# A change to a kernel

A Trainium2 kernel in Tile for eight cores. Each change is traced through the code before it is run; then its result is given, and at the end why.

## The inputs

From the reference program:

~~~python
D_MODEL = 1024
BATCH = 1
SEQ = 512
DEPTH = 1
PLE_DIM = 256
D_CONV = 512
CONV_A_WIDTH = 3
N_HEADS = 4
HEAD_K = 128
HEAD_V = 128
D_DN_K = N_HEADS * HEAD_K
D_DN_V = N_HEADS * HEAD_V
CONV_DN_WIDTH = 3
CHUNK = 64
D_FF = 4 * D_MODEL
EPS = 1e-6
SPLITS = (D_CONV, D_CONV, D_CONV, 2 * D_DN_K + D_DN_V, D_DN_V,
          N_HEADS, N_HEADS, N_HEADS, N_HEADS, D_MODEL, D_MODEL)
D_IN_PROJ = sum(SPLITS)
kernel_name = "hybrid_gated_conv_deltanet_encoder_block"
_drawn_inputs = setup_float32
def setup_float32(seed: int = 0) -> dict:
    key = jax.random.key(0)
    ks = jax.random.split(key, 24)
    L = DEPTH
    f32 = jnp.float32
    def dense(k, fan_in, fan_out):
        return jax.random.normal(k, (L, fan_in, fan_out), f32) * fan_in ** -0.5
    def gain(k, n):
        return 1.0 + 0.02 * jax.random.normal(k, (L, n), f32)
    a_log_f = jnp.log(jax.random.uniform(ks[5], (L, N_HEADS), f32, 1.0, 16.0))
    a_log_b = jnp.log(jax.random.uniform(ks[6], (L, N_HEADS), f32, 1.0, 16.0))
    def dt_bias(k):
        u = jax.random.uniform(k, (L, N_HEADS), f32)
        dt = jnp.exp(u * (jnp.log(0.1) - jnp.log(0.001)) + jnp.log(0.001))
        return dt + jnp.log(-jnp.expm1(-dt))
    return {
        "x": jax.random.normal(ks[0], (BATCH, SEQ, D_MODEL), f32),
        "p": jax.random.normal(ks[1], (DEPTH, BATCH, SEQ, PLE_DIM), f32),
        "g_mix": gain(ks[2], D_MODEL),
        "w_in": dense(ks[3], D_MODEL, D_IN_PROJ),
        "conv_a": jax.random.normal(ks[4], (L, CONV_A_WIDTH, D_CONV), f32) * CONV_A_WIDTH ** -0.5,
        "conv_qkv": jax.random.normal(ks[7], (L, CONV_DN_WIDTH, 2 * D_DN_K + D_DN_V), f32) * CONV_DN_WIDTH ** -0.5,
        "a_log_f": a_log_f,
        "a_log_b": a_log_b,
        "dt_bias_f": dt_bias(ks[8]),
        "dt_bias_b": dt_bias(ks[9]),
        "g_dn_norm": gain(ks[10], HEAD_V),
        "w_a_out": dense(ks[11], D_CONV, D_MODEL),
        "w_dn_out": dense(ks[12], D_DN_V, D_MODEL),
        "w_o": dense(ks[13], D_MODEL, D_MODEL),
        "g_ffn": gain(ks[14], D_MODEL),
        "w_ff1": dense(ks[15], D_MODEL, D_FF),
        "w_ff2": dense(ks[16], D_FF, D_MODEL),
        "g_ple": gain(ks[17], D_MODEL),
        "w_ple_gate": dense(ks[18], D_MODEL, D_MODEL),
        "w_ple_proj": dense(ks[19], PLE_DIM, D_MODEL),
        "g_final": 1.0 + 0.02 * jax.random.normal(ks[20], (D_MODEL,), f32),
    }
def setup_float32(seed=0):
    import zlib
    import numpy as np
    out = dict(_drawn_inputs(seed))
    spreads = {}
    factors = {'g_mix': 2.929,
     'a_log_f': 24.317,
     'g_dn_norm': 35.199,
     'g_ffn': 13.674,
     'g_ple': 200.0,
     'g_final': 25.949,
     'dt_bias_f': 51.32,
     'w_ple_gate': 24.48,
     'p': 8.0,
     'w_ple_proj': 8.0}
    for name, (base, spread) in spreads.items():
        noise = np.random.default_rng([zlib.crc32(name.encode()), seed]).standard_normal(out[name].shape)
        drawn = base * np.exp(spread * noise) if base else spread * noise
        out[name] = __import__('jax').numpy.asarray(drawn.astype(out[name].dtype))
    for name, factor in factors.items():
        out[name] = (out[name] * factor).astype(out[name].dtype)
    return out
def setup_inputs():
    return {k: jnp.asarray(v).astype(jnp.bfloat16) for k, v in setup_float32(0).items()}
~~~

## The kernel

This version passes the check below. Parts that the changes do not touch are left out, as marked.

~~~python
import numpy as np
import ml_dtypes
import concourse.bass as bass
import concourse.tile as tile
from concourse import mybir
BF = mybir.dt.bfloat16
F32 = mybir.dt.float32
F16 = mybir.dt.float16
SYNC = mybir.DependencyInfo(mybir.DependencyClass.Sync, mybir.DependencyReason.DATA)
NOSYNC = mybir.DependencyInfo(mybir.DependencyClass.NoSync, mybir.DependencyReason.DATA)
ACT = mybir.ActivationFunctionType
ALU = mybir.AluOpType
GROUPS = [list(range(8))]
EPS = 1e-6
KEEP = 11
FILL = (500, 500, 0, 1800, 400, 450, 250, 400, 300, 300, 300)
def input_shard_spec():
    eight = ("core_a", "core_b", "hbm")
    return {
        "w_ff1": (None, None, eight),
        "w_ff2": (None, eight, None),
    }
# ... lines 23 to 25 left out
    ident = (j_ == i_).astype(np.float32)
# ... lines 27 to 30 left out
        same = (j_ // (2 * b)) == (i_ // (2 * b))
# ... lines 32 to 37 left out
def kernel(tc, ins, outs):
# ... lines 39 to 45 left out
    with ExitStack() as es:
        sb = es.enter_context(tc.sbuf_pool(name="sb", bufs=1))
        pp = es.enter_context(tc.psum_pool(name="pp", bufs=1))
        def T(name, shape, dt=BF):
            return sb.tile(shape, dt, name=name)
        def TT(name, shape, dt, tag, bufs):
            return sb.tile(shape, dt, name=name, tag=tag, bufs=bufs)
        def PS(shape, dt=F32, tag="ps"):
            return pp.tile(shape, dt, name=tag, tag=tag, bufs={"ps": 4, "pq": 2, "pf": 2}[tag])
        H_PIECES = 4
        F_PIECES = ((0, 1), (2, 3), (4, 5), (6,), (7,))
        rec_e = T("rec_e", [128, 8, 2, 32])
        rec_g = T("rec_g", [128, 8, 4, 32])
        rec_o = T("rec_o", [128, 8, 64])
        rec_h = [T(f"rec_h{i}", [128, 8, 2, 64]) for i in range(H_PIECES)]
        rec_f = [T(f"rec_f{i}", [128, 8, len(p), 64]) for i, p in enumerate(F_PIECES)]
# ... lines 62 to 67 left out
        def table(name, after=()):
            p = nc.scalar.preload_act_table_set(name)
            for a in after:
                tc.add_manual_dep(p.ins, a.ins.name, NOSYNC, reason="table order")
            def use(a):
                tc.add_manual_dep(a.ins, p.ins.name, NOSYNC, reason="table order")
                return a
            return use
        with tc.manual_schedule(engines={mybir.EngineType.SP}):
# ... lines 77 to 88 left out
            def keep_warm(n, width):
                for _ in range(n):
                    nc.tensor.matmul(ps_w[:, 0:width], lhsT=warm[:, 0:128], rhs=warm[:, 0:width], start=True, stop=True)
            tab_ln = table("natural_log_exp_and_others")
            x_all = TT("x_all", [128, 4, 1024], BF, "s_x", 1)
            x_sb = [x_all[:, n, :] for n in range(4)]
            for n in range(4):
                blk = n + dr * (3 - 2 * n)
                nc.sync.dma_start(out=x_sb[n], in_=ins["x"][0, bass.ds(blk * 128, 128), :])
            sc_row = T("sc_row", [1, 16])
            for q, nm in enumerate(("a_log_f", "a_log_b", "dt_bias_f", "dt_bias_b")):
                (nc.gpsimd if q < 2 else nc.scalar).dma_start(out=sc_row[:, 4 * q:4 * q + 4], in_=ins[nm][:, :])
            rows = T("rows", [64, 128])
            nc.vector.memset(rows[:], 0.0)
            nc.gpsimd.dma_start(out=rows[0:12, :], in_=ins["conv_a"][0].rearrange("j (k c) -> (j k) c", c=128))
            nc.gpsimd.dma_start(out=rows[32:40, :], in_=ins["g_ffn"][0].rearrange("(k c) -> k c", c=128))
            nc.gpsimd.dma_start(out=rows[40:48, :], in_=ins["g_ple"][0].rearrange("(k c) -> k c", c=128))
            nc.gpsimd.dma_start(out=rows[48:49, :], in_=ins["g_dn_norm"][:, :])
            wq = {}
            w_qkv = TT("w_qkv", [128, 3, 8, 128], BF, "s_q", 1)
            w_bxcz = TT("w_bxcz", [128, 4, 8, 128], BF, "s_b", 1)
            w_ab = T("w_ab", [128, 8, 16])
            cb = T("cb", [128, 10, 128])
            for i, (nm, off) in enumerate((("k", 2048), ("q", 1536), ("v", 2560))):
                wq[nm] = w_qkv[:, i]
                nc.sync.dma_start(out=wq[nm], in_=w_in[:, :, bass.ds(off + hd * 128, 128)])
                if i == 0:
                    nc.sync.dma_start(out=w_ab[:], in_=w_in[:, :, 3584:3600])
                    nc.sync.dma_start(out=cb[:], in_=t_bf[:])
            for i, (nm, off) in enumerate((("b", 0), ("x", 1024), ("c", 512), ("z", 3072))):
                wq[nm] = w_bxcz[:, i]
                nc.sync.dma_start(out=wq[nm], in_=w_in[:, :, bass.ds(off + hd * 128, 128)])
            wg = {}
            w_gate2 = TT("w_gate2", [128, 2, 8, 256], BF, "s_g", 1)
            for i, (nm, off) in enumerate((("ga", 3600), ("gd", 4624))):
                wg[nm] = w_gate2[:, i]
                nc.sync.dma_start(out=wg[nm], in_=w_in[:, :, bass.ds(off + hd * 256, 256)])
            w_a = T("w_a", [128, 4, 1024])
            nc.sync.dma_start(out=w_a[:], in_=ins["w_a_out"][0].rearrange("(k p) c -> p k c", p=128))
            w_d = T("w_d", [128, 4, 1024])
            nc.sync.dma_start(out=w_d[:], in_=ins["w_dn_out"][0].rearrange("(k p) c -> p k c", p=128))
            x_own = T("x_own", [64, 1024])
            p_own = T("p_own", [64, 256])
            for s in range(2):
                st = pid * 32 if s == 0 else 480 - pid * 32
                nc.sync.dma_start(out=x_own[32 * s:32 * s + 32, :], in_=ins["x"][0, bass.ds(st, 32), :])
                nc.sync.dma_start(out=p_own[32 * s:32 * s + 32, :], in_=ins["p"][0, 0, bass.ds(st, 32), :])
            gf = T("gf", [128, 512])
            for s in range(2):
                src = ins["g_final"][512 * s:512 * s + 512]
                nc.sync.dma_start(out=gf[64 * s:64 * s + 64, :], in_=src.unsqueeze(0).to_broadcast([64, 512]))
            w_o = T("w_o", [128, 8, 1024])
            nc.sync.dma_start(out=w_o[:], in_=ins["w_o"][0].rearrange("(k p) c -> p k c", p=128))
        ident = cp[:, 0, :]
        perm = T("perm", [128, 128], F16)
        nc.vector.tensor_copy(perm[:], cp[:, bass.ds(dr, 1), :].rearrange("p o c -> p (o c)"))
        incl, low = cb[:, 0, :], cb[:, 1, :]
        fold_f = T("fold_f", [128, 128], F32)
        nc.gpsimd.tensor_copy(fold_f[:], cb[:, 2, :])
        ones_b = T("ones_b", [128, 128])
        nc.vector.memset(ones_b[:], 1.0)
        one_t = T("one_t", [128, 1], F32)
        nc.vector.memset(one_t[:], 1.0)
        half = T("half", [128, 8], F32)
        nc.vector.memset(half[:, 0:4], 0.5)
        nc.vector.memset(half[:, 4:8], -0.5)
        eps_t = T("eps_t", [128, 1], F32)
        nc.vector.memset(eps_t[:], EPS)
        xT = TT("xT", [128, 8, 512], F16, "s_xT", 1)
        ssq = T("ssq", [128, 4], F32)
        lnx = T("lnx", [128, 4], F32)
# ... lines 160 to 162 left out
        def stat(n):
            junk = TT(f"junk{n}", [128, 1024], BF, "f2k", 6)
            if n % 2 == 0:
                nc.scalar.activation(junk[:], x_sb[n], ACT.Square, accum_out=ssq[:, n:n + 1])
            else:
                nc.vector.scalar_tensor_tensor(out=junk[:], in0=x_sb[n], scalar=1.0, in1=x_sb[n],
                                               op0=ALU.mult, op1=ALU.mult, accum_out=ssq[:, n:n + 1])
        def normalize(hf):
            hs = slice(2 * hf, 2 * hf + 2)
            tab_ln(nc.scalar.activation(lnx[:, hs], ssq[:, hs], ACT.Ln, scale=1.0 / 1024, bias=eps_t[:]))
            ln_exp.append(tab_ln(nc.scalar.activation(rx[:, hs], lnx[:, hs], ACT.Exp, scale=-0.5)))
            for n in (2 * hf, 2 * hf + 1):
                if hf == 0:
                    nc.scalar.activation(perm_n[:, n, :], perm[:], ACT.Copy, scale=rx[:, n:n + 1])
                else:
                    nc.vector.tensor_scalar(out=perm_n[:, n, :], in0=perm[:], scalar1=rx[:, n:n + 1], scalar2=None, op0=ALU.mult)
        def transposes(hf):
            for k in range(8):
                ps = PS([128, 256], tag=("ps", "pf")[k % 2])
                for n in range(2):
                    nc.tensor.matmul(ps[:, 128 * n:128 * n + 128], lhsT=x_sb[2 * hf + n][:, 128 * k:128 * k + 128],
                                     rhs=perm_n[:, 2 * hf + n, :], start=True, stop=True)
                dst = xT[:, k, 256 * hf:256 * hf + 256]
                if k in ((1, 3, 5, 7) if hf == 0 else (1, 3, 5)):
                    ln_exp.append(nc.scalar.activation(dst, ps[:], ACT.Copy, scale=gm[:, k:k + 1]))
                else:
                    nc.vector.tensor_scalar(out=dst, in0=ps[:], scalar1=gm[:, k:k + 1], scalar2=None, op0=ALU.mult)
        pe_order = tc.manual_schedule(engines={mybir.EngineType.PE})
        pe_order.__enter__()
        keep_warm(6, 512)
        ps = PS([128, 36], BF)
# ... lines 194 to 209 left out
        ps = PS([128, 8], BF)
        nc.tensor.transpose(ps[:], rows0[:], ident[0:8, 0:8])
        nc.vector.tensor_copy(gm[:], ps[:])
        ps = PS([128, 16])
# ... lines 214 to 228 left out
        tab_sp = table("softplus", ln_exp)
        def split(name, src, n, rows=128):
            hi = T(name + "_hi", [rows, n])
            nc.vector.tensor_copy(hi[:], src)
            lo = T(name + "_lo", [rows, n])
            nc.vector.tensor_tensor(lo[:], src, hi[:], ALU.subtract)
            return hi, lo
        ps = PS([128, 64], BF, tag="pq")
# ... lines 237 to 239 left out
        g_ffn, g_ple, g_dn = pc[:, 32:40], pc[:, 40:48], pc[:, 48:49]
# ... lines 241 to 248 left out
        def fill(ns):
            while ns > 0 and jobs:
                try:
                    ns -= next(jobs[0])
                except StopIteration:
                    jobs.pop(0)
        def finish(job):
            while job in jobs:
                fill(1)
        def matmuls(shape, tag, calls, done, dt=F32):
            ps = PS(shape, dt, tag=tag)
            todo = calls(ps)
            for i, (cols, kw) in enumerate(todo):
                nc.tensor.matmul(**kw)
                if i == len(todo) - 1:
                    done(ps)
                yield cols * 0.52
        def proj(w, lo, hi, tag, done):
            return matmuls([128, hi - lo], tag, lambda ps: [
                (hi - lo, dict(out=ps[:], lhsT=w[:, k, :], rhs=xT[:, k, lo:hi], start=(k == 0), stop=(k == 7))) for k in range(8)], done)
        def run(job):
            for _ in job:
                pass
# ... lines 272 to 279 left out
        def conv_silu(nm, t, lo, hi, tag, name, bufs):
            def done(ps):
                th = TT(f"th_{nm}", [128, hi - lo], F32, name, bufs)
                exp_tanh.append(tab_exp(nc.scalar.activation(th[:], ps[:], ACT.Tanh)))
                nc.vector.scalar_tensor_tensor(out=act[nm][:, lo:hi], in0=th[:], scalar=1.0, in1=ps[:], op0=ALU.add, op1=ALU.mult)
            return matmuls([128, hi - lo], tag, lambda ps: [
                (hi - lo, dict(out=ps[:], lhsT=diag[:, t, j, :], rhs=pre[nm][:, lo + j:hi + j], start=(j == 0), stop=(j == 2))) for j in range(3)], done)
# ... lines 287 to 312 left out
        def evac(nm):
            def done(ps):
                nc.scalar.activation(pre[nm][:, 1:513], ps[:], ACT.Copy)
            return done
# ... lines 317 to 325 left out
        ps = PS([128, 12], tag="pq")
# ... lines 327 to 331 left out
        ps = PS([128, 512], tag="pq")
# ... lines 333 to 341 left out
        NT = T("NT", [128, 4, 128], F16)
        nm_all = TT("nm_all", [128, 7, 4, 128], F16, "big", 1)
        nm = [nm_all[:, l] for l in range(7)]
        P, X = [None, None], [None, None]
# ... lines 346 to 385 left out
        qt = T("qt", [128, 512])
        def flip(src, n0, done):
            return matmuls([128, 2, 128], "pq", lambda ps: [
                (128, dict(out=ps[:, n, :], lhsT=src[:, 128 * (n0 + n):128 * (n0 + n) + 128], rhs=ident, start=True, stop=True)) for n in range(2)], done)
        def flip_k(n0):
            ns = slice(n0, n0 + 2)
            def done(ps):
                for n in range(2):
                    nc.scalar.activation(vk[:, n0 + n, 128:256], ps[:, n, :], ACT.Copy, scale=egc[:, n0 + n:n0 + n + 1])
                nc.vector.tensor_tensor(kd[:, ns], ps[:], r2d[:, ns].unsqueeze(2).to_broadcast([128, 2, 128]), ALU.mult)
            return flip(kT, n0, done)
        def flip_v(n0):
            ns = slice(n0, n0 + 2)
            def done(ps):
                nc.vector.tensor_tensor(vk[:, ns, 0:128], ps[:], kn[:, ns].unsqueeze(2).to_broadcast([128, 2, 128]), ALU.mult)
            return flip(vT, n0, done)
        def scores(n0):
            def done(ps):
                for n in range(2):
                    nc.vector.scalar_tensor_tensor(out=aT[:, n0 + n, :], in0=ps[:, n, :], scalar=r2[:, n0 + n:n0 + n + 1],
                                                   in1=e_in[:, n0 + n, :], op0=ALU.mult, op1=ALU.mult)
            return matmuls([128, 2, 128], "pq", lambda ps: [
                (128, dict(out=ps[:, n, :], lhsT=kT[:, 128 * (n0 + n):128 * (n0 + n) + 128], rhs=qT[:, 128 * (n0 + n):128 * (n0 + n) + 128],
                           start=True, stop=True)) for n in range(2)], done)
        def rows_calls(parts, rhs):
            def calls(ps, w=128):
                return [(w, dict(out=ps[:, w * n:w * n + w], lhsT=p[:, n:n + 1].to_broadcast([w, 128]), rhs=rhs,
                                 start=(i == 0), stop=(i == len(parts) - 1))) for n in range(4) for i, p in enumerate(parts)]
            return calls
# ... lines 415 to 417 left out
        def q_norm(ps):
            q2 = T("q2", [128, 4], F32)
            nc.vector.tensor_scalar(out=q2[:], in0=ps[:], scalar1=EPS, scalar2=128.0, op0=ALU.add, op1=ALU.mult)
            nc.gpsimd.tensor_tensor(rq[:], q2[:], half[:, 4:8], ALU.pow)
        def scaled_q():
            nc.gpsimd.tensor_tensor(qt[:], qT[:], egrow[:], ALU.mult)
            nc.scalar.activation(qsq[:], qT[:], ACT.Square)
            yield 0
        def q_row():
            yield from matmuls([128, 512], "pq", rows_calls(split("rq", rq[:], 4), ident),
                               lambda ps: exp_tanh.append(nc.scalar.activation(rq_row[:], ps[:], ACT.Copy)))
        snd_e = T("snd_e", [128, 8, 2, 32])
        def slot(m):
            return snd_e[:, :, m, :]
        def v32(ap):
            return ap.rearrange("p (j c) -> p j c", c=32)
        def TE(name, n, dt=F32):
            return TT(name, [128, n], dt, "te", 5)
# ... lines 436 to 439 left out
        def z_done(ps):
            zt = TE("zt", 256)
            exp_tanh.append(tab_exp(nc.scalar.activation(zt[:], ps[:], ACT.Tanh, scale=0.5)))
            nc.vector.scalar_tensor_tensor(out=slot(1), in0=v32(zt[:]), scalar=1.0, in1=v32(ps[:]), op0=ALU.add, op1=ALU.mult)
# ... lines 444 to 473 left out
        for l in range(1, 7):
            Y = [None, None]
# ... lines 476 to 504 left out
        UW = T("UW", [128, 4, 256])
        for n in range(4):
# ... lines 507 to 510 left out
            else:
                nc.vector.tensor_scalar(out=UW[:, n, :], in0=ps[:], scalar1=beta[:, n:n + 1], scalar2=None, op0=ALU.mult)
        fill(FILL[7])
        MT = T("MT", [128, 2, 128])
        S = []
        def state(n):
            ps = PS([128, 128])
            nc.tensor.matmul(ps[:], lhsT=kd[:, n, :], rhs=UW[:, n, 0:128], start=True, stop=(n == 0))
            if n:
                nc.tensor.matmul(ps[:], lhsT=MT[:, n - 1, :], rhs=S[-1][:], start=False, stop=True)
            s_ = T(f"S{n}", [128, 128])
            exp_tanh.append(nc.scalar.activation(s_[:], ps[:], ACT.Copy))
            S.append(s_)
        state(0)
        for n in (1, 2):
            ps = PS([128, 128])
            nc.tensor.matmul(ps[:], lhsT=UW[:, n, 128:256], rhs=kd[:, n, :], start=True, stop=True)
            nc.vector.scalar_tensor_tensor(out=MT[:, n - 1, :], in0=ident, scalar=egc[:, 4 + n:5 + n], in1=ps[:],
                                           op0=ALU.mult, op1=ALU.subtract)
        fill(FILL[8])
        finish(q_ready)
        ps = PS([128, 3, 128])
        for n in (1, 2, 3):
            nc.tensor.matmul(ps[:, n - 1, :], lhsT=UW[:, n, 128:256], rhs=aT[:, n, :], start=True, stop=True)
        qe = T("qe", [128, 3, 128])
        nc.vector.tensor_tensor(qe[:], qt[:, 128:512].rearrange("p (n c) -> p n c", c=128), ps[:], ALU.subtract)
# ... lines 537 to 541 left out
        for g in range(2):
            ps_o = PS([128, 256])
            for n in (2 * g, 2 * g + 1):
                s = slice(128 * (n % 2), 128 * (n % 2) + 128)
                nc.tensor.matmul(ps_o[:, s], lhsT=UW[:, n, 0:128], rhs=aT[:, n, :], start=True, stop=(n == 0))
                if n:
                    nc.tensor.matmul(ps_o[:, s], lhsT=S[n - 1][:], rhs=qe[:, n - 1, :], start=False, stop=True)
            if g == 0:
                fill(1.0e6)
# ... lines 551 to 553 left out
        inc = cc.remote_dma_broadcast_einops(rec_e[:], snd_e[:], remote_sem=cc.sems[0], rearrange="R p S m c -> S p R m c")
        cc.wait_inc(cc.sems[0], inc, acquire=[rec_e[:]])
        inc = cc.remote_dma_broadcast_einops(rec_o[:], snd_o[:], remote_sem=cc.sems[1], rearrange="R p S c -> S p R c")
        cc.wait_inc(cc.sems[1], inc, acquire=[rec_o[:]])
        snd_g = T("snd_g", [128, 8, 4, 32])
        def gate_job(i, w, c):
            def done(ps):
                gt = TE(f"gt{i}", 256)
                exp_tanh.append(tab_exp(nc.scalar.activation(gt[:], ps[:], ACT.Tanh, scale=0.5)))
                nc.vector.tensor_scalar(out=snd_g[:, :, i, :], in0=v32(gt[:]), scalar1=0.5, scalar2=0.5, op0=ALU.mult, op1=ALU.add)
            return proj(w[:, :, 128 * c:128 * c + 128], 0, 256, "pf", done)
        for i, (nm_, c) in enumerate((("ga", 0), ("ga", 1), ("gd", 0), ("gd", 1))):
            run(gate_job(i, wg[nm_], c))
        inc = cc.remote_dma_broadcast_einops(rec_g[:], snd_g[:], remote_sem=cc.sems[2], rearrange="R p S m c -> S p R m c")
        cc.wait_inc(cc.sems[2], inc, acquire=[rec_g[:]])
        pe_order.__exit__(None, None, None)
        def unpack(name, m, eng):
            t = T(name, [128, 4, 64])
            eng(t[:, :, 0:32], rec_e[:, 0:8:2, m, :])
            eng(t[:, :, 32:64], rec_e[:, 1:8:2, m, ::-1])
            return t
        def act_copy(o, i):
            return nc.scalar.activation(o, i, ACT.Copy)
        zg = T("zg", [128, 4, 64])
        nc.vector.tensor_scalar(out=zg[:, :, 0:32], in0=rec_e[:, 0:8:2, 1, :], scalar1=g_dn, scalar2=0.5, op0=ALU.mult, op1=ALU.mult)
        nc.vector.tensor_scalar(out=zg[:, :, 32:64], in0=rec_e[:, 1:8:2, 1, ::-1], scalar1=g_dn, scalar2=0.5, op0=ALU.mult, op1=ALU.mult)
        os_ = T("os_", [128, 4, 64], F32)
        nc.vector.tensor_tensor(os_[:], rec_o[:, 0:8:2, :], rec_o[:, 1:8:2, ::-1], ALU.add)
        def load_after(tile_, src, dep):
            d = nc.sync.dma_start(out=tile_[:], in_=src.rearrange("(k p) c -> p k c", p=128))
            tc.add_manual_dep(d.ins, dep.ins.name, SYNC, reason="keep the queues free for the exchange")
        pT = T("pT", [128, 2, 64])
        ps = PS([128, 2, 64], BF, tag="pf")
        for k in range(2):
            nc.tensor.transpose(ps[:, k, :], p_own[:, 128 * k:128 * k + 128], ident[0:64, 0:64])
        nc.vector.tensor_copy(pT[:], ps[:])
        osq = T("osq", [128, 256])
        nc.scalar.activation(osq[:], os_[:].rearrange("p h c -> p (h c)"), ACT.Square)
        ps = PS([64, 4])
        for h in range(4):
            nc.tensor.matmul(ps[:, h:h + 1], lhsT=osq[:, 64 * h:64 * h + 64], rhs=ones_b[:, 0:1], start=True, stop=True)
        mo = T("mo", [64, 4], F32)
        nc.vector.tensor_scalar(out=mo[:], in0=ps[:], scalar1=1.0 / 128, scalar2=EPS, op0=ALU.mult, op1=ALU.add)
        ro = T("ro", [64, 4], F32)
        nc.gpsimd.tensor_tensor(ro[:], mo[:], half[0:64, 4:8], ALU.pow)
        ps = PS([128, 256])
        for m in rows_calls(split("ro", ro[:], 4, 64), ident[0:64, 0:64])(ps, 64):
            nc.tensor.matmul(**m[1])
        oz = TT("oz", [128, 4, 64], F32, "te", 5)
        nc.vector.tensor_tensor(oz[:], os_[:], zg[:], ALU.mult)
        yd = T("yd", [128, 4, 64])
        nc.vector.tensor_tensor(yd[:], oz[:], ps[:].rearrange("p (h c) -> p h c", h=4), ALU.mult)
        ya = unpack("ya", 0, nc.vector.tensor_copy)
        sg = T("sg", [128, 2, 8, 64])
        for a in range(2):
            for c in range(2):
                nc.gpsimd.tensor_copy(sg[:, a, c:8:2, 0:32], rec_g[:, 0:8:2, 2 * a + c, :])
                got_g = act_copy(sg[:, a, c:8:2, 32:64], rec_g[:, 1:8:2, 2 * a + c, ::-1])
        w_1 = TT("w_1", [128, 8, 512], BF, "s_b", 1)
        load_after(w_1, ins["w_ff1"][0], got_g)
        w_p = TT("w_p", [128, 2, 1024], BF, "s_q", 1)
        load_after(w_p, ins["w_ple_proj"][0], got_g)
        ma = TT("ma", [128, 8, 64], F32, "f2k", 6)
        for g in range(2):
            ps = PS([128, 4, 64], tag="pf")
            for mm in range(4):
                m = 4 * g + mm
                for k in range(4):
                    nc.tensor.matmul(ps[:, mm, :], lhsT=w_a[:, k, 128 * m:128 * m + 128], rhs=ya[:, k, :], start=(k == 0), stop=(k == 3))
            nc.vector.tensor_tensor(ma[:, 4 * g:4 * g + 4], ps[:], sg[:, 0, 4 * g:4 * g + 4], ALU.mult)
        md = TT("md", [128, 8, 64], F32, "f2k", 6)
        mg = T("mg", [128, 8, 64])
        for g in range(4):
            ps = PS([128, 2, 64])
            gs = slice(2 * g, 2 * g + 2)
            for mm in range(2):
                m = 2 * g + mm
                for k in range(4):
                    nc.tensor.matmul(ps[:, mm, :], lhsT=w_d[:, k, 128 * m:128 * m + 128], rhs=yd[:, k, :], start=(k == 0), stop=(k == 3))
            nc.vector.tensor_tensor(md[:, gs], ps[:], sg[:, 1, gs], ALU.mult)
            nc.vector.tensor_tensor(mg[:, gs], md[:, gs], ma[:, gs], ALU.add)
        h1 = T("h1", [128, 8, 64], F32)
        hsq = T("hsq", [128, 8, 2, 64])
        for g in range(H_PIECES):
            gs = slice(2 * g, 2 * g + 2)
            ps = PS([128, 2, 64], tag=("pq", "pf")[g % 2])
            for mm in range(2):
                m = 2 * g + mm
                nc.tensor.matmul(ps[:, mm, :], lhsT=x_own[:, 128 * m:128 * m + 128], rhs=ident[0:64, 0:64], start=True, stop=False)
                for k in range(8):
                    nc.tensor.matmul(ps[:, mm, :], lhsT=w_o[:, k, 128 * m:128 * m + 128], rhs=mg[:, k, :], start=False, stop=(k == 7))
            s = T(f"snd_h{g}", [128, 2, 64])
            last_h = nc.vector.tensor_tensor(s[:], ps[:], g_ffn[:, gs].unsqueeze(2).to_broadcast([128, 2, 64]), ALU.mult)
            nc.scalar.activation(h1[:, gs, :], ps[:], ACT.Copy)
            nc.scalar.activation(hsq[:, gs], ps[:].unsqueeze(2).to_broadcast([128, 2, 2, 64]), ACT.Square)
            inc = cc.remote_dma_broadcast_einops(rec_h[g][:], s[:], remote_sem=sem_h[g], repeat="R p k c -> S p R k c")
            cc.wait_inc(sem_h[g], inc, acquire=[rec_h[g][:]])
        es.enter_context(tc.manual_schedule(engines={mybir.EngineType.PE}))
        ps = PS([128, 65], tag="pf")
        for k in range(8):
            nc.tensor.matmul(ps[:, 0:64], lhsT=ones_b[:], rhs=hsq[:, k, 0, :], start=(k == 0), stop=(k == 7))
        for k in range(8):
            nc.tensor.matmul(ps[:, 64:65], lhsT=hsq[:, k].rearrange("p a c -> p (a c)"), rhs=ones_b[:, 0:1], start=(k == 0), stop=(k == 7))
        rh = T("rh", [128, 65], F32)
        nc.vector.tensor_scalar(out=rh[:], in0=ps[:], scalar1=1.0 / 1024, scalar2=EPS, op0=ALU.mult, op1=ALU.add)
        h1r = T("h1r", [128, 8, 64])
        nc.vector.tensor_tensor(h1r[:], h1[:], rh[:, 0:64].unsqueeze(1).to_broadcast([128, 8, 64]), ALU.mult)
        r2c = T("r2c", [128, 1], F32)
        nc.vector.reciprocal(r2c[:], rh[:, 64:65])
        rh4 = T("rh4", [128, 1], F32)
        nc.vector.scalar_tensor_tensor(out=rh4[:], in0=rh[:, 64:65], scalar=4.0 * EPS, in1=rh[:, 64:65], op0=ALU.mult, op1=ALU.mult)
        ps_f = [PS([128, 512], tag="ps") for m in range(4)]
        def ffn1(g):
            for m in range(4):
                for kk in range(2):
                    k = 2 * g + kk
                    nc.tensor.matmul(ps_f[m][:], lhsT=w_1[:, k, 128 * m:128 * m + 128], rhs=rec_h[g][:, :, kk, :],
                                     start=(k == 0), stop=(k == 7))
        for g in range(H_PIECES):
            ffn1(g)
        w_2 = TT("w_2", [128, 4, 1024], BF, "s_x", 1)
        load_after(w_2, ins["w_ff2"][0], last_h)
        w_gt = []
        for i, tag in enumerate(("s_xT", "s_g")):
            t = TT(f"w_g{i}", [128, 4, 1024], BF, tag, 1)
            load_after(t, ins["w_ple_gate"][0, 512 * i:512 * i + 512], last_h)
            w_gt.append(t)
        fa = TT("fa", [128, 4, 512], BF, "big", 1)
        for m in range(4):
            r = TT(f"fr{m}", [128, 512], F32, "f2k", 6)
            if m == 2:
                nc.vector.tensor_scalar(out=r[:], in0=ps_f[m][:], scalar1=0.0, scalar2=None, op0=ALU.max)
            else:
                nc.scalar.activation(r[:], ps_f[m][:], ACT.Relu)
            if m % 2 == 0:
                nc.vector.tensor_tensor(fa[:, m, :], r[:], r[:], ALU.mult)
            else:
                nc.scalar.activation(fa[:, m, :], r[:], ACT.Square)
        order = []
        order += [(d, m) for m in range(3) for d in range(4)] + [(d, 3) for d in range(4)]
        order += [(d, m) for d in range(4, 8) for m in range(4)]
        piece_of = {d: (i, p.index(d)) for i, p in enumerate(F_PIECES) for d in p}
        snd_f = [T(f"snd_f{i}", [128, 8, len(p), 64]) for i, p in enumerate(F_PIECES)]
        psd = {}
        for d, m in order:
            if m == 0:
                psd[d] = PS([128, 512], tag=("pq", "pf")[d % 2])
            nc.tensor.matmul(psd[d][:], lhsT=w_2[:, m, 128 * d:128 * d + 128], rhs=fa[:, m, :], start=(m == 0), stop=(m == 3))
            if m == 3:
                i, j = piece_of[d]
                src = psd[d][:].rearrange("p (s c) -> p s c", c=64)
                if d % 2 == 0:
                    nc.scalar.activation(snd_f[i][:, :, j, :], src, ACT.Copy)
                else:
                    nc.vector.tensor_copy(snd_f[i][:, :, j, :], src)
                if j == len(F_PIECES[i]) - 1:
                    inc = cc.remote_dma_broadcast_einops(rec_f[i][:], snd_f[i][:], remote_sem=sem_f[i], rearrange="R p S k c -> S p R k c")
                    cc.wait_inc(sem_f[i], inc, acquire=[rec_f[i][:]])
        h2g = T("h2g", [128, 8, 64])
        h2b = T("h2b", [128, 8, 64])
        h2s2 = T("h2s2", [128, 8, 2, 64])
        ps_g = PS([128, 512], tag="pf")
        ps_h = PS([128, 512], tag="pq")
        ps_m = PS([128, 1], tag="pf")
        ps = PS([128, 512], tag="ps")
        for k in range(2):
            for c in range(2):
                nc.tensor.matmul(ps[64 * c:64 * c + 64, :], lhsT=pT[:, k, :], rhs=w_p[:, k, 512 * c:512 * c + 512], start=(k == 0), stop=(k == 1))
        pj = TT("pj", [128, 512], F32, "f2k", 6)
        nc.scalar.activation(pj[:], ps[:], ACT.Copy, scale=0.5)
        def reduce(i):
            pcs = F_PIECES[i]
            n = len(pcs)
            ks = slice(pcs[0], pcs[-1] + 1)
            ps = PS([128, n, 64])
            nc.tensor.matmul(ps[:], lhsT=ident, rhs=h1r[:, ks], start=True, stop=False)
            for r in range(8):
                nc.tensor.matmul(ps[:], lhsT=ident, rhs=rec_f[i][:, r], start=False, stop=(r == 7))
            nc.vector.tensor_tensor(h2g[:, ks], ps[:], g_ple[:, ks].unsqueeze(2).to_broadcast([128, n, 64]), ALU.mult)
            nc.scalar.activation(h2s2[:, ks], ps[:].unsqueeze(2).to_broadcast([128, n, 2, 64]), ACT.Square)
            nc.vector.tensor_copy(h2b[:, ks], ps[:])
        def gate(i):
            for k in F_PIECES[i]:
                for c in range(2):
                    nc.tensor.matmul(ps_g[64 * c:64 * c + 64, :], lhsT=h2g[:, k, :], rhs=w_gt[k // 4][:, k % 4, 512 * c:512 * c + 512],
                                     start=(k == 0), stop=(k == 7))
        def square_sum(i):
            for k in F_PIECES[i]:
                nc.tensor.matmul(ps_m[:], lhsT=h2s2[:, k].rearrange("p a c -> p (a c)"), rhs=ones_b[:, 0:1], start=(k == 0), stop=(k == 7))
        def residual(i):
            for k in F_PIECES[i]:
                c = k // 4
                nc.tensor.matmul(ps_h[64 * c:64 * c + 64, 128 * (k % 4):128 * (k % 4) + 128], lhsT=h2b[:, k, :], rhs=ident, start=True, stop=True)
        reduce(0)
        reduce(1)
        gate(0)
        reduce(2)
        gate(1)
        square_sum(0)
        residual(0)
        reduce(3)
        gate(2)
        square_sum(1)
        residual(1)
        reduce(4)
        gate(3)
        for i in (2, 3):
            square_sum(i)
            residual(i)
        square_sum(4)
        gate(4)
        residual(4)
        ms2 = T("ms2", [128, 1], F32)
        nc.vector.tensor_scalar(out=ms2[:], in0=ps_m[:], scalar1=4.0 / 1024, scalar2=rh4[:], op0=ALU.mult, op1=ALU.add)
        rs2h = T("rs2h", [128, 1], F32)
        nc.gpsimd.tensor_tensor(rs2h[:], ms2[:], half[:, 4:5], ALU.pow)
        last = []
        gth = TT("gth", [128, 512], F32, "f2k", 6)
        gp = TT("gp", [128, 512], F32, "f2k", 6)
        h3 = TT("h3", [128, 512], F32, "f2k", 6)
        ss3 = T("ss3", [128, 2], F32)
        junk3 = T("junk3", [128, 512])
        for c in range(2):
            cs = slice(256 * c, 256 * c + 256)
            last.append(tab_exp(nc.scalar.activation(gth[:, cs], ps_g[:, cs], ACT.Tanh, scale=rs2h[:])))
            nc.vector.scalar_tensor_tensor(out=gp[:, cs], in0=gth[:, cs], scalar=1.0, in1=pj[:, cs], op0=ALU.add, op1=ALU.mult)
            nc.vector.scalar_tensor_tensor(out=h3[:, cs], in0=ps_h[:, cs], scalar=r2c[:], in1=gp[:, cs], op0=ALU.mult, op1=ALU.add)
            if c == 0:
                nc.scalar.activation(junk3[:, cs], h3[:, cs], ACT.Square, accum_out=ss3[:, c:c + 1])
            else:
                nc.vector.scalar_tensor_tensor(out=junk3[:, cs], in0=h3[:, cs], scalar=1.0, in1=h3[:, cs], op0=ALU.mult, op1=ALU.mult,
                                               accum_out=ss3[:, c:c + 1])
        ps = PS([128, 2])
        nc.tensor.matmul(ps[:, 0:1], lhsT=fold_f, rhs=ss3[:, 0:1], start=True, stop=False)
        nc.tensor.matmul(ps[:, 0:1], lhsT=fold_f, rhs=ss3[:, 1:2], start=False, stop=True)
        tab_ln3 = table("natural_log_exp_and_others", last)
        ln3 = T("ln3", [128, 1], F32)
        tab_ln3(nc.scalar.activation(ln3[:], ps[:, 0:1], ACT.Ln, scale=1.0 / 1024, bias=eps_t[:]))
        rs3 = T("rs3", [128, 1], F32)
        tab_ln3(nc.scalar.activation(rs3[:], ln3[:], ACT.Exp, scale=-0.5))
        yo = T("yo", [128, 2, 256])
        for c in range(2):
            cs = slice(256 * c, 256 * c + 256)
            nc.vector.scalar_tensor_tensor(out=yo[:, c, :], in0=h3[:, cs], scalar=rs3[:], in1=gf[:, cs], op0=ALU.mult, op1=ALU.mult)
            inc = cc.remote_dma_broadcast_einops(rec_y[c][:], yo[:, c, :], remote_sem=sem_y[c], repeat="R p c -> S p R c")
            cc.wait_inc(sem_y[c], inc, acquire=[rec_y[c][:]])
        for c in range(2):
            for h in range(2):
                for s in range(2):
                    col = slice(512 * h + 256 * c, 512 * h + 256 * c + 256)
                    if s == 0:
                        dst = out[0, 0:256, col].rearrange("(R r) c -> r R c", r=32)
                        src = rec_y[c][64 * h:64 * h + 32, :, :]
                    else:
                        dst = out[0, 256:512, col].rearrange("(R r) c -> r R c", r=32)
                        src = rec_y[c][64 * h + 32:64 * h + 64, ::-1, :]
                    (nc.sync, nc.scalar, nc.gpsimd, nc.sync)[2 * h + s].dma_start(out=dst, in_=src)
~~~

## The check

Each version is built for the chip and then run in the instruction-level simulator with its race detector on. The run must end, and the outputs must be finite and agree with the reference within bounds. A version can fail by a data race, a semaphore race, a deadlock, NaN or inf, wrong values, a read of memory that it has not written, or a refusal by the build. The simulator fills memory that was never written with NaN and refuses most reads of bytes that still belong to an earlier tile. Tile gives a tile its slot at its first write; tiles of one tag take their slots in the order in which the code first writes them, while other ready work may be reordered; a deadlock over slots is found when the kernel is built. The race detector takes semaphore waits and drains, with what follows from them, as order. Queue order serves between TensorE's matmuls and transposes, except in the row-tile case below; on another engine it does not order a compute instruction's write after an earlier compute instruction's read, whatever the distance. It also counts as data races, when nothing orders them, two engines on one PSUM bank and 32-partition quadrant, reads included; two matmuls from different row tiles of one tiling mode into one bank and quadrant; and two Pool instructions in which different Q7 cores both read or both write the same 16 partitions, the cores being counted from each operand's start partition. A wait on an engine's compute instruction covers its earlier compute instructions. Most reads of SBUF or PSUM bytes last written under another tensor's name are refused, padding included.

## Change 1, to the kernel above

~~~diff
--- before.py
+++ after.py
@@ -137,6 +137,8 @@
             for s in range(2):
                 src = ins["g_final"][512 * s:512 * s + 512]
                 nc.sync.dma_start(out=gf[64 * s:64 * s + 64, :], in_=src.unsqueeze(0).to_broadcast([64, 512]))
+            w_p = TT("w_p", [128, 2, 1024], BF, "s_q", 1)
+            nc.sync.dma_start(out=w_p[:], in_=ins["w_ple_proj"][0].rearrange("(k p) c -> p k c", p=128))
             w_o = T("w_o", [128, 8, 1024])
             nc.sync.dma_start(out=w_o[:], in_=ins["w_o"][0].rearrange("(k p) c -> p k c", p=128))
         ident = cp[:, 0, :]
@@ -560,20 +562,17 @@
             def done(ps):
                 gt = TE(f"gt{i}", 256)
                 exp_tanh.append(tab_exp(nc.scalar.activation(gt[:], ps[:], ACT.Tanh, scale=0.5)))
-                nc.vector.tensor_scalar(out=snd_g[:, :, i, :], in0=v32(gt[:]), scalar1=0.5, scalar2=0.5, op0=ALU.mult, op1=ALU.add)
+                nc.gpsimd.tensor_scalar(snd_g[:, :, i, :], v32(gt[:]), 0.5, 0.5, op0=ALU.mult, op1=ALU.add)
             return proj(w[:, :, 128 * c:128 * c + 128], 0, 256, "pf", done)
         for i, (nm_, c) in enumerate((("ga", 0), ("ga", 1), ("gd", 0), ("gd", 1))):
             run(gate_job(i, wg[nm_], c))
         inc = cc.remote_dma_broadcast_einops(rec_g[:], snd_g[:], remote_sem=cc.sems[2], rearrange="R p S m c -> S p R m c")
         cc.wait_inc(cc.sems[2], inc, acquire=[rec_g[:]])
-        pe_order.__exit__(None, None, None)
         def unpack(name, m, eng):
             t = T(name, [128, 4, 64])
             eng(t[:, :, 0:32], rec_e[:, 0:8:2, m, :])
             eng(t[:, :, 32:64], rec_e[:, 1:8:2, m, ::-1])
             return t
-        def act_copy(o, i):
-            return nc.scalar.activation(o, i, ACT.Copy)
         zg = T("zg", [128, 4, 64])
         nc.vector.tensor_scalar(out=zg[:, :, 0:32], in0=rec_e[:, 0:8:2, 1, :], scalar1=g_dn, scalar2=0.5, op0=ALU.mult, op1=ALU.mult)
         nc.vector.tensor_scalar(out=zg[:, :, 32:64], in0=rec_e[:, 1:8:2, 1, ::-1], scalar1=g_dn, scalar2=0.5, op0=ALU.mult, op1=ALU.mult)
@@ -582,45 +581,56 @@
         def load_after(tile_, src, dep):
             d = nc.sync.dma_start(out=tile_[:], in_=src.rearrange("(k p) c -> p k c", p=128))
             tc.add_manual_dep(d.ins, dep.ins.name, SYNC, reason="keep the queues free for the exchange")
-        pT = T("pT", [128, 2, 64])
-        ps = PS([128, 2, 64], BF, tag="pf")
-        for k in range(2):
-            nc.tensor.transpose(ps[:, k, :], p_own[:, 128 * k:128 * k + 128], ident[0:64, 0:64])
-        nc.vector.tensor_copy(pT[:], ps[:])
         osq = T("osq", [128, 256])
-        nc.scalar.activation(osq[:], os_[:].rearrange("p h c -> p (h c)"), ACT.Square)
-        ps = PS([64, 4])
-        for h in range(4):
-            nc.tensor.matmul(ps[:, h:h + 1], lhsT=osq[:, 64 * h:64 * h + 64], rhs=ones_b[:, 0:1], start=True, stop=True)
-        mo = T("mo", [64, 4], F32)
-        nc.vector.tensor_scalar(out=mo[:], in0=ps[:], scalar1=1.0 / 128, scalar2=EPS, op0=ALU.mult, op1=ALU.add)
-        ro = T("ro", [64, 4], F32)
-        nc.gpsimd.tensor_tensor(ro[:], mo[:], half[0:64, 4:8], ALU.pow)
-        ps = PS([128, 256])
-        for m in rows_calls(split("ro", ro[:], 4, 64), ident[0:64, 0:64])(ps, 64):
-            nc.tensor.matmul(**m[1])
+        osf = os_[:].rearrange("p h c -> p (h c)")
+        nc.vector.tensor_tensor(osq[:], osf, osf, ALU.mult)
+        ya = unpack("ya", 0, nc.vector.tensor_copy)
         oz = TT("oz", [128, 4, 64], F32, "te", 5)
         nc.vector.tensor_tensor(oz[:], os_[:], zg[:], ALU.mult)
-        yd = T("yd", [128, 4, 64])
-        nc.vector.tensor_tensor(yd[:], oz[:], ps[:].rearrange("p (h c) -> p h c", h=4), ALU.mult)
-        ya = unpack("ya", 0, nc.vector.tensor_copy)
-        sg = T("sg", [128, 2, 8, 64])
-        for a in range(2):
-            for c in range(2):
-                nc.gpsimd.tensor_copy(sg[:, a, c:8:2, 0:32], rec_g[:, 0:8:2, 2 * a + c, :])
-                got_g = act_copy(sg[:, a, c:8:2, 32:64], rec_g[:, 1:8:2, 2 * a + c, ::-1])
-        w_1 = TT("w_1", [128, 8, 512], BF, "s_b", 1)
-        load_after(w_1, ins["w_ff1"][0], got_g)
-        w_p = TT("w_p", [128, 2, 1024], BF, "s_q", 1)
-        load_after(w_p, ins["w_ple_proj"][0], got_g)
-        ma = TT("ma", [128, 8, 64], F32, "f2k", 6)
+        ps = PS([128, 2])
+        for h in range(4):
+            c = h // 2
+            nc.tensor.matmul(ps[64 * c:64 * c + 64, h % 2:h % 2 + 1], lhsT=osq[:, 64 * h:64 * h + 64], rhs=ones_b[:, 0:1], start=True, stop=True)
+        mo = T("mo", [128, 2], F32)
+        nc.vector.tensor_scalar(out=mo[:], in0=ps[:], scalar1=1.0 / 128, scalar2=EPS, op0=ALU.mult, op1=ALU.add)
+        ro = T("ro", [128, 2], F32)
+        nc.gpsimd.tensor_tensor(ro[:], mo[:], half[:, 4:6], ALU.pow)
+        am = TT("am", [128, 8, 64], F32, "f2k", 6)
         for g in range(2):
             ps = PS([128, 4, 64], tag="pf")
             for mm in range(4):
                 m = 4 * g + mm
                 for k in range(4):
                     nc.tensor.matmul(ps[:, mm, :], lhsT=w_a[:, k, 128 * m:128 * m + 128], rhs=ya[:, k, :], start=(k == 0), stop=(k == 3))
-            nc.vector.tensor_tensor(ma[:, 4 * g:4 * g + 4], ps[:], sg[:, 0, 4 * g:4 * g + 4], ALU.mult)
+            nc.scalar.activation(am[:, 4 * g:4 * g + 4], ps[:], ACT.Copy)
+        pT = T("pT", [128, 2, 64])
+        ps = PS([128, 2, 64], BF, tag="pf")
+        for k in range(2):
+            nc.tensor.transpose(ps[:, k, :], p_own[:, 128 * k:128 * k + 128], ident[0:64, 0:64])
+        nc.scalar.activation(pT[:], ps[:], ACT.Copy)
+        ps = PS([128, 512], tag="pq")
+        for k in range(2):
+            for c in range(2):
+                nc.tensor.matmul(ps[64 * c:64 * c + 64, :], lhsT=pT[:, k, :], rhs=w_p[:, k, 512 * c:512 * c + 512], start=(k == 0), stop=(k == 1))
+        pj = T("pj", [128, 512], F32)
+        nc.scalar.activation(pj[:], ps[:], ACT.Copy, scale=0.5)
+        ro_parts = split("ro", ro[:], 2)
+        ps_r = PS([128, 4, 64])
+        for h in range(4):
+            c = slice(64 * (h // 2), 64 * (h // 2) + 64)
+            for i, p in enumerate(ro_parts):
+                nc.tensor.matmul(ps_r[:, h, :], lhsT=p[c, h % 2:h % 2 + 1].to_broadcast([64, 128]), rhs=ident[c, c], start=(i == 0), stop=(i == 1))
+        yd = T("yd", [128, 4, 64])
+        nc.vector.tensor_tensor(yd[:], oz[:], ps_r[:], ALU.mult)
+        ma = TT("ma", [128, 8, 64], F32, "f2k", 6)
+        for g in range(2):
+            hs = slice(4 * g, 4 * g + 4)
+            v = ma[:, hs].rearrange("p (h c) t -> p h c t", c=2)
+            a = am[:, hs].rearrange("p (h c) t -> p h c t", c=2)
+            nc.gpsimd.tensor_tensor(v[:, :, :, 0:32], a[:, :, :, 0:32], rec_g[:, 4 * g:4 * g + 4:2, 0:2, :], ALU.mult)
+            got_g = nc.gpsimd.tensor_tensor(v[:, :, :, 32:64], a[:, :, :, 32:64], rec_g[:, 4 * g + 1:4 * g + 4:2, 0:2, ::-1], ALU.mult)
+        w_1 = TT("w_1", [128, 8, 512], BF, "s_b", 1)
+        load_after(w_1, ins["w_ff1"][0], got_g)
         md = TT("md", [128, 8, 64], F32, "f2k", 6)
         mg = T("mg", [128, 8, 64])
         for g in range(4):
@@ -630,8 +640,10 @@
                 m = 2 * g + mm
                 for k in range(4):
                     nc.tensor.matmul(ps[:, mm, :], lhsT=w_d[:, k, 128 * m:128 * m + 128], rhs=yd[:, k, :], start=(k == 0), stop=(k == 3))
-            nc.vector.tensor_tensor(md[:, gs], ps[:], sg[:, 1, gs], ALU.mult)
+            nc.vector.tensor_tensor(md[:, gs, 0:32], ps[:, :, 0:32], rec_g[:, 2 * g, 2:4, :], ALU.mult)
+            nc.vector.tensor_tensor(md[:, gs, 32:64], ps[:, :, 32:64], rec_g[:, 2 * g + 1, 2:4, ::-1], ALU.mult)
             nc.vector.tensor_tensor(mg[:, gs], md[:, gs], ma[:, gs], ALU.add)
+        pe_order.__exit__(None, None, None)
         h1 = T("h1", [128, 8, 64], F32)
         hsq = T("hsq", [128, 8, 2, 64])
         for g in range(H_PIECES):
@@ -649,6 +661,14 @@
             inc = cc.remote_dma_broadcast_einops(rec_h[g][:], s[:], remote_sem=sem_h[g], repeat="R p k c -> S p R k c")
             cc.wait_inc(sem_h[g], inc, acquire=[rec_h[g][:]])
         es.enter_context(tc.manual_schedule(engines={mybir.EngineType.PE}))
+        ps_f = [PS([128, 512], tag="ps") for m in range(4)]
+        def ffn1(g):
+            for m in range(4):
+                for kk in range(2):
+                    k = 2 * g + kk
+                    nc.tensor.matmul(ps_f[m][:], lhsT=w_1[:, k, 128 * m:128 * m + 128], rhs=rec_h[g][:, :, kk, :],
+                                     start=(k == 0), stop=(k == 7))
+        ffn1(0)
         ps = PS([128, 65], tag="pf")
         for k in range(8):
             nc.tensor.matmul(ps[:, 0:64], lhsT=ones_b[:], rhs=hsq[:, k, 0, :], start=(k == 0), stop=(k == 7))
@@ -662,14 +682,7 @@
         nc.vector.reciprocal(r2c[:], rh[:, 64:65])
         rh4 = T("rh4", [128, 1], F32)
         nc.vector.scalar_tensor_tensor(out=rh4[:], in0=rh[:, 64:65], scalar=4.0 * EPS, in1=rh[:, 64:65], op0=ALU.mult, op1=ALU.mult)
-        ps_f = [PS([128, 512], tag="ps") for m in range(4)]
-        def ffn1(g):
-            for m in range(4):
-                for kk in range(2):
-                    k = 2 * g + kk
-                    nc.tensor.matmul(ps_f[m][:], lhsT=w_1[:, k, 128 * m:128 * m + 128], rhs=rec_h[g][:, :, kk, :],
-                                     start=(k == 0), stop=(k == 7))
-        for g in range(H_PIECES):
+        for g in range(1, H_PIECES):
             ffn1(g)
         w_2 = TT("w_2", [128, 4, 1024], BF, "s_x", 1)
         load_after(w_2, ins["w_ff2"][0], last_h)
@@ -702,7 +715,7 @@
             if m == 3:
                 i, j = piece_of[d]
                 src = psd[d][:].rearrange("p (s c) -> p s c", c=64)
-                if d % 2 == 0:
+                if d % 2 == 0 or d > 4:
                     nc.scalar.activation(snd_f[i][:, :, j, :], src, ACT.Copy)
                 else:
                     nc.vector.tensor_copy(snd_f[i][:, :, j, :], src)
@@ -715,12 +728,12 @@
         ps_g = PS([128, 512], tag="pf")
         ps_h = PS([128, 512], tag="pq")
         ps_m = PS([128, 1], tag="pf")
-        ps = PS([128, 512], tag="ps")
-        for k in range(2):
-            for c in range(2):
-                nc.tensor.matmul(ps[64 * c:64 * c + 64, :], lhsT=pT[:, k, :], rhs=w_p[:, k, 512 * c:512 * c + 512], start=(k == 0), stop=(k == 1))
-        pj = TT("pj", [128, 512], F32, "f2k", 6)
-        nc.scalar.activation(pj[:], ps[:], ACT.Copy, scale=0.5)
+        def evacuate(i, src):
+            ks = slice(F_PIECES[i][0], F_PIECES[i][-1] + 1)
+            n = len(F_PIECES[i])
+            nc.vector.tensor_tensor(h2g[:, ks], src, g_ple[:, ks].unsqueeze(2).to_broadcast([128, n, 64]), ALU.mult)
+            nc.scalar.activation(h2s2[:, ks], src.unsqueeze(2).to_broadcast([128, n, 2, 64]), ACT.Square)
+            nc.scalar.activation(h2b[:, ks], src, ACT.Copy)
         def reduce(i):
             pcs = F_PIECES[i]
             n = len(pcs)
@@ -729,9 +742,20 @@
             nc.tensor.matmul(ps[:], lhsT=ident, rhs=h1r[:, ks], start=True, stop=False)
             for r in range(8):
                 nc.tensor.matmul(ps[:], lhsT=ident, rhs=rec_f[i][:, r], start=False, stop=(r == 7))
-            nc.vector.tensor_tensor(h2g[:, ks], ps[:], g_ple[:, ks].unsqueeze(2).to_broadcast([128, n, 64]), ALU.mult)
-            nc.scalar.activation(h2s2[:, ks], ps[:].unsqueeze(2).to_broadcast([128, n, 2, 64]), ACT.Square)
-            nc.vector.tensor_copy(h2b[:, ks], ps[:])
+            evacuate(i, ps[:])
+        def reduce_dve(i):
+            pcs = F_PIECES[i]
+            n = len(pcs)
+            ks = slice(pcs[0], pcs[-1] + 1)
+            a = TT(f"ra{i}", [128, 4, n, 64], F32, "f2k", 6)
+            nc.vector.tensor_tensor(a[:], rec_f[i][:, 0:4], rec_f[i][:, 4:8], ALU.add)
+            b = TT(f"rb{i}", [128, 2, n, 64], F32, "te", 5)
+            nc.vector.tensor_tensor(b[:], a[:, 0:2], a[:, 2:4], ALU.add)
+            c = TT(f"rc{i}", [128, n, 64], F32, "te", 5)
+            nc.vector.tensor_tensor(c[:], b[:, 0], b[:, 1], ALU.add)
+            t = TT(f"rt{i}", [128, n, 64], F32, "te", 5)
+            nc.vector.tensor_tensor(t[:], c[:], h1r[:, ks], ALU.add)
+            evacuate(i, t[:])
         def gate(i):
             for k in F_PIECES[i]:
                 for c in range(2):
@@ -744,24 +768,23 @@
             for k in F_PIECES[i]:
                 c = k // 4
                 nc.tensor.matmul(ps_h[64 * c:64 * c + 64, 128 * (k % 4):128 * (k % 4) + 128], lhsT=h2b[:, k, :], rhs=ident, start=True, stop=True)
-        reduce(0)
-        reduce(1)
+        reduce_dve(0)
+        reduce_dve(1)
         gate(0)
         reduce(2)
         gate(1)
-        square_sum(0)
-        residual(0)
-        reduce(3)
-        gate(2)
-        square_sum(1)
-        residual(1)
-        reduce(4)
-        gate(3)
-        for i in (2, 3):
+        for i in (0, 1):
             square_sum(i)
             residual(i)
-        square_sum(4)
+        reduce(3)
+        reduce(4)
+        gate(2)
+        for i in (2, 3, 4):
+            square_sum(i)
+        residual(2)
+        gate(3)
         gate(4)
+        residual(3)
         residual(4)
         ms2 = T("ms2", [128, 1], F32)
         nc.vector.tensor_scalar(out=ms2[:], in0=ps_m[:], scalar1=4.0 / 1024, scalar2=rh4[:], op0=ALU.mult, op1=ALU.add)
~~~

### Trace

1. Hunks in diff order.
- `w_p` (tag `s_q`, 1 slot) is now loaded inside the SP manual schedule, before `w_o`.
- The `snd_g` affine moves from VectorE to GpSimd.
- `pe_order.__exit__` moves down past the `mg` loop. `act_copy` is removed.
- The norm block is rewritten. `osq` comes from VectorE, the squares go to a `[128, 2]` PSUM tile, and `mo`, `ro` become `[128, 2]`. `am` is new (`f2k`), `pj` moves up, `pT` moves down after `am`, and `ps_r` `[128, 4, 64]` (tag `ps`) is new. `sg` goes, and `ma` is built on GpSimd straight from `rec_g`.
- `md` takes its gates directly from `rec_g`.
- `ps_f` and `ffn1(0)` move ahead of the `hsq` sums.
- The ACT/VectorE split of `snd_f` changes for d = 5, 7.
- `evacuate` and `reduce_dve` are new (`f2k`, `te`), and the tail order on PE changes.

2. Can the early `w_p` load deadlock? Its slot holds `w_qkv`, read only by the k, q, v projections. These need `x_all` and `w_qkv`, both queued on SP earlier. Behind `w_p` in the printed SP block stands only `w_o`, whose first reader is the `h1` loop. No printed cycle exists. The job lines that read `wq` are partly left out.

3. Is `nc.gpsimd.tensor_scalar(snd_g[:, :, i, :], v32(gt[:]), 0.5, 0.5, ...)` legal? `gt` is an SBUF `te` tile and `snd_g` is SBUF, so no PSUM is touched. Both operands start at partition 0, so core k serves partitions 16k to 16k+15 throughout. The broadcast reads the named tile `snd_g`, so Tile draws the wait.

4. Square sums: `ps[64 * c:64 * c + 64, h % 2:h % 2 + 1]`, with lhsT `osq[:, 64h:64h+64]`. h=0 gives partitions 0-63 column 0; h=1 gives 0-63 column 1; h=2 gives 64-127 column 0; h=3 gives 64-127 column 1. K is 128 each time, so only column tiles differ, never row tiles. Each group is one matmul: h=1's start clears bits in quadrants 0 and 1 but not h=0's data. `ro[64c + t, h % 2]` therefore holds head h, token t, and `half[:, 4:6]` is -0.5 in both columns.

5. `am`: two `pf` tiles of 1 KiB, evacuated by ScalarE to a 2048-byte `f2k` tile. `pT`: same transposes as before, another evacuating engine. `pj` matmuls: k=0,c=0 starts on quadrants 0-1; k=0,c=1 starts on quadrants 2-3; the k=1 pair accumulates. The zero regions are disjoint by quadrant. The contraction is 128 rows, so there is a single row tile. `pj` adds 2048 bytes and `sg` (2·8·64·2 = 2048) leaves, so space is about even.

6. The broadcast of `ro`:
`c = slice(64 * (h // 2), 64 * (h // 2) + 64)` and
`nc.tensor.matmul(ps_r[:, h, :], lhsT=p[c, h % 2:h % 2 + 1].to_broadcast([64, 128]), rhs=ident[c, c], ...)`.
By hand, with two parts i each:
- h=0: operand partitions 0-63, output partitions 0-127, bytes 0-255 of the bank.
- h=1: operand partitions 0-63, bytes 256-511.
- h=2: operand partitions 64-127, bytes 512-767.
- h=3: operand partitions 64-127, bytes 768-1023.

The values are right: `ident[c, c]` is the 64×64 identity in either half.

Do the halves sit in different row tiles? K is 64, and the row of the tile position follows from where lhsT and rhs start in SBUF. So h=0,1 run at row 0 and h=2,3 at row 64. M is 128 in all eight, so the tiling mode is the same. All eight write the one 2 KiB bank of `ps_r` on all four quadrants.

7. Does anything order h=1, i=1 before h=2, i=0? Both are TensorE instructions on one PSUM tile, so Tile gives queue order only. No instruction of another engine stands between them: `split` is evaluated before the loop, and the only reader, the `yd` multiply, comes after all eight. Manual PE order fixes issue; it adds no wait between row tiles. The Trainium skill's PSUM page says different row tiles may not access one bank at the same time, that the ISA does not prevent it, and that such writes raise the collision error or give wrong sums. Disjoint columns do not help, since the conflict is by bank and quadrant. The check names this pair as a data race. The suspicion stands.

8. Was the old code in the same situation? It used `rows_calls(split("ro", ro[:], 4, 64), ident[0:64, 0:64])`, with all operands at partitions 0-63: one row tile. The `h1` loop mixes `x_own` (K=64, row 0) with `w_o` (K=128) in one bank, which is two tiling modes, not two row tiles of one. So the upper-half operand is new here.

9. `ma` on GpSimd: `rec_g[:, 4g:4g+4:2, 0:2, :]` is [128, 2, 2, 32], matching `v[:, :, :, 0:32]`. With m = 4g+2h+c, the old `sg[:, 0, m, 0:32]` came from R = 4g+2h, part c; equal. The odd slice 4g+1, 4g+3 with reversed columns also matches. Three free dims each, all in SBUF. `md` for g=3 reads R = 6 and 7, parts 2 and 3, again as `sg[:, 1]` held.

10. PE order: `ffn1(0)` takes all four `ps` slots. Their previous holders are read by work not depending on `ffn1`, and `rec_h[0]` is sent before. The `hsq` sums use `pf`. No cycle.

11. `reduce_dve(0)`: `ra0` is 4·2·64·4 = 2048 bytes (`f2k`) and `rb0` is 1024 (`te`), both within slot size. `h2s2`, `h2b`, `h2g` are written before their PE readers in code order. `square_sum` runs k = 0 to 7 in order, with start at 0 and stop at 7. `gate` likewise runs pieces 0 to 4. Nothing fails.

12. Weighing: the only fault found is in step 6, two row tiles (rows 0 and 64, mode 64×128) writing the `ps_r` bank on the same quadrants with nothing but queue order between. The pair is adjacent on PE on every schedule, so it should be met whatever else is reordered. Values and slots look sound otherwise. The forecast is a data race reported at the `ps_r` matmuls, between h=1 and h=2.

Verdict before the run: it fails with a data race (chance of passing: 4 in 100).

### Result

The version failed with a data race.

~~~text
concourse.bass_interp.WorkerRaceCondition: Worker process crashed during simulation: 1 (exit code 1), 2 (exit code 1), 3 (exit code 1), 4 (exit code 1), 5 (exit code 1), 6 (exit code 1), 7 (exit code 1), 8 (exit code 1)
Worker 1 raised bass_rust.PsumBankConflict: PSUM bank conflict (core 0): PE WRITE(ps_1036) and the earlier PE WRITE(ps_1036) both use PSUM bank 3, partitions 0-31, and nothing orders them: the earlier instruction is PE instruction #784 and engine PE is only synchronized with PE instructions through #766. PSUM collision: two Tensor Engine matmuls from different row tiles (stationary operands at SBUF partitions 0 and 64, tiling mode 64x128) write the same PSUM bank quadrant (partitions 0-127 and 0-127) without ordering. The PE array runs different row tiles of one tiling mode concurrently; on tr [cut]
Prior Instruction I-1040 :  PE Matmult out=[dt.float32@ps_1036_set+64:[[256, 128], [1, 64]]] in=[dt.bfloat16@cp_119_set:[[256, 64], [1, 64]], dt.bfloat16@ro_lo_1034_set+1:[[2, 64], [0, 128]]] start_tensor_calc=False stop_tensor_calc=True tile_size=(64, 128) tile_position=(0, 0) ldweights=False  layer=timed_kernel
Current Instruction I-1041 :  PE Matmult out=[dt.float32@ps_1036_set+128:[[256, 128], [1, 64]]] in=[dt.bfloat16@cp_119_set+16448:[[256, 64], [1, 64]], dt.bfloat16@ro_hi_1032_set+128:[[2, 64], [0, 128]]] start_tensor_calc=True stop_tensor_calc=False tile_size=(64, 128) tile_position=(64, 0) ldweights=False  layer=timed_kernel
Prior Instruction Traceback:
File "kernel.py", line 622, in kernel
nc.tensor.matmul(ps_r[:, h, :], lhsT=p[c, h % 2:h % 2 + 1].to_broadcast([64, 128]), rhs=ident[c, c], start=(i == 0), stop=(i == 1))
~~~

## Trying a fix

Steps 6 and 7 found this. I-1040 is h=1 reading ro_lo at tile_position (0, 0); I-1041 is h=2 reading ro_hi at (64, 0). Both write ps_1036 in bank 3, with PE #784 unordered. Each row tile needs its own PSUM tile.

~~~diff
--- before.py
+++ after.py
@@ -616,11 +616,12 @@
         nc.scalar.activation(pj[:], ps[:], ACT.Copy, scale=0.5)
         ro_parts = split("ro", ro[:], 2)
-        ps_r = PS([128, 4, 64])
+        ps_r = [PS([128, 2, 64]) for _ in range(2)]
         for h in range(4):
             c = slice(64 * (h // 2), 64 * (h // 2) + 64)
             for i, p in enumerate(ro_parts):
-                nc.tensor.matmul(ps_r[:, h, :], lhsT=p[c, h % 2:h % 2 + 1].to_broadcast([64, 128]), rhs=ident[c, c], start=(i == 0), stop=(i == 1))
+                nc.tensor.matmul(ps_r[h // 2][:, h % 2, :], lhsT=p[c, h % 2:h % 2 + 1].to_broadcast([64, 128]), rhs=ident[c, c], start=(i == 0), stop=(i == 1))
         yd = T("yd", [128, 4, 64])
-        nc.vector.tensor_tensor(yd[:], oz[:], ps_r[:], ALU.mult)
+        for g in range(2):
+            nc.vector.tensor_tensor(yd[:, 2 * g:2 * g + 2], oz[:, 2 * g:2 * g + 2], ps_r[g][:], ALU.mult)
         ma = TT("ma", [128, 8, 64], F32, "f2k", 6)
         for g in range(2):
~~~

Heads 0 and 1 write one bank from row 0, heads 2 and 3 another from row 64, so no bank holds both row tiles. The pair takes two of the four ps slots, and each is released by its own yd multiply before the slot is reused; PSUM does not grow. The values stay the same. The remaining risk is a fault later in the large change that this early stop hid, such as one in the moved PE order or the tail reduction. Chance of passing: 87 in 100.

The patched version passed the check.

The run confirms that with `ps_r[0]` and `ps_r[1]` the check finds no race and no second fault behind it; the patched version was not run on a chip. The patch cures the fault: the row tiles write different banks, with no wait added between them. It costs one more `ps` slot and a second `yd` multiply.

## Why change 1 failed

The deciding rule stands in the message and in the Trainium skill's PSUM page: different row tiles of one mode may not write one bank and quadrant at the same time, and queue order does not keep them apart. Before the change every operand of this broadcast started at partition 0. A chip would be harmed too: the page measured error 1004 at four or more fp32 columns per matmul, and these write 64. This kernel on a chip: not run.

The trace in hindsight. Step 6 found the two row tiles in one bank, and step 7 asked what orders h=1, i=1 before h=2, i=0, which is the pair in the message. Recounted: 64 fp32 columns are 256 bytes, four heads 1024 bytes, within one bank; `sg` 2·8·64·2 = 2048; `ra0` 4·2·64·4 = 2048; `rb0` 1024. Steps 6, 7 and 8 decide the case and hold. Step 2 rested partly on left-out lines that read `wq`; step 10's account of the previous `ps` holders was asserted without quoting their readers. The patched version keeps the early `w_p`, the GpSimd gate, `ma` and the early `ffn1(0)`, so its pass settles those doubts for the check, not for the chip.

To carry over. When a change folds data into partition groups and then contracts over each group (K=64 here), compare the start partitions of the stationary operands of all matmuls into one PSUM bank. Different row tiles of one tiling mode, such as starts at 0 and 64 here, that write a common quadrant of that bank need separate PSUM tiles, an ordering wait or an explicit drain.
